# A change to a kernel

A Trainium2 kernel in Tile. Each change is traced through the code before it is run; then its result is given, and at the end why.

## The inputs

From the reference program:

~~~python
D_MODEL = 1024
BATCH = 1
SEQ = 512
DEPTH = 2
GRID_W = 64
CTX_LEN = 256
D_FF = 2816
GLA_HEADS = 4
GLA_DK = 64
GLA_DV = 128
GLA_QK = GLA_HEADS * GLA_DK
GLA_V = GLA_HEADS * GLA_DV
GLA_RANK = 16
GLA_TAU = 16.0
GLA_CHUNK = 64
MLA_HEADS = 4
MLA_D_NOPE = 128
MLA_D_ROPE = 64
MLA_D_V = 128
MLA_D_CQ = 384
MLA_D_CKV = 128
MLA_SCALE = (MLA_D_NOPE + MLA_D_ROPE) ** -0.5
NA_HEADS = 16
NA_HEAD_DIM = 64
NA_KH = 8
NA_KW = 16
ROPE_BASE = 10000.0
Q_BLOCK = 128
EPS = 1e-6
N_EVEN = (DEPTH + 1) // 2
N_ODD = DEPTH // 2
ALPHA = (2 * DEPTH) ** 0.25
BETA = (8 * DEPTH) ** -0.25
EVEN_SIZES = (GLA_QK, GLA_QK, GLA_V, GLA_V, GLA_RANK, GLA_RANK, MLA_D_CQ, MLA_D_CKV, MLA_D_ROPE)
EVEN_OUT_IN = GLA_V + MLA_HEADS * MLA_D_V
NA_WIDTH = NA_HEADS * NA_HEAD_DIM
kernel_name = 'hybrid_gla_mla_natten_macaron_deepnorm'
_drawn_inputs = setup_inputs
def setup_inputs(seed: int = 0) -> dict:
    key = jax.random.key(seed)
    it = iter(list(jax.random.split(key, 32)))
    nrm = lambda shape, scale: jax.random.normal(next(it), shape, jnp.float32) * scale
    D = D_MODEL
    gate_base = jnp.tile(jnp.concatenate([jnp.zeros((2 * D,), jnp.float32), jnp.ones((D,), jnp.float32)]), 3)
    return {
        'x': nrm((BATCH, SEQ, D), 1.0),
        'c': nrm((BATCH, D), 1.0),
        'ctx': nrm((BATCH, CTX_LEN, D), 1.0),
        'c_ctx': nrm((D,), 1.0),
        'ada_w': nrm((DEPTH, D, 9 * D), 0.5 * D ** -0.5),
        'ada_b': gate_base + nrm((DEPTH, 9 * D), 0.02),
        'ffn1_w_in': nrm((DEPTH, D, 2 * D_FF), D ** -0.5),
        'ffn1_w_out': nrm((DEPTH, D_FF, D), BETA * D_FF ** -0.5),
        'ffn2_w_in': nrm((DEPTH, D, 2 * D_FF), D ** -0.5),
        'ffn2_w_out': nrm((DEPTH, D_FF, D), BETA * D_FF ** -0.5),
        'even_w_in': nrm((N_EVEN, D, sum(EVEN_SIZES)), D ** -0.5),
        'gla_wg2_f': nrm((N_EVEN, GLA_RANK, GLA_QK), GLA_RANK ** -0.5),
        'gla_bg_f': nrm((N_EVEN, GLA_QK), 0.5),
        'gla_wg2_b': nrm((N_EVEN, GLA_RANK, GLA_QK), GLA_RANK ** -0.5),
        'gla_bg_b': nrm((N_EVEN, GLA_QK), 0.5),
        'gla_norm_g': 1.0 + nrm((N_EVEN, GLA_DV), 0.02),
        'mla_q_norm_g': 1.0 + nrm((N_EVEN, MLA_D_CQ), 0.02),
        'mla_kv_norm_g': 1.0 + nrm((N_EVEN, MLA_D_CKV), 0.02),
        'mla_w_uq': nrm((N_EVEN, MLA_D_CQ, MLA_HEADS * (MLA_D_NOPE + MLA_D_ROPE)), MLA_D_CQ ** -0.5),
        'mla_w_ukv': nrm((N_EVEN, MLA_D_CKV, MLA_HEADS * (MLA_D_NOPE + MLA_D_V)), MLA_D_CKV ** -0.5),
        'even_w_out': nrm((N_EVEN, EVEN_OUT_IN, D), BETA * EVEN_OUT_IN ** -0.5),
        'na_w_in': nrm((N_ODD, D, 3 * NA_WIDTH), D ** -0.5),
        'na_rpb': nrm((N_ODD, NA_HEADS, 2 * NA_KH - 1, 2 * NA_KW - 1), 0.5),
        'na_w_out': nrm((N_ODD, NA_WIDTH, D), BETA * NA_WIDTH ** -0.5),
    }
def setup_inputs(seed=0):
    import zlib
    import numpy as np
    out = dict(_drawn_inputs(seed))
    spreads = {}
    factors = {'gla_wg2_f': 2.762,
     'gla_wg2_b': 2.682,
     'gla_norm_g': 8.0,
     'mla_q_norm_g': 8.0,
     'mla_kv_norm_g': 8.0,
     'na_rpb': 4.718}
    for name, (base, spread) in spreads.items():
        noise = np.random.default_rng([zlib.crc32(name.encode()), seed]).standard_normal(out[name].shape)
        drawn = base * np.exp(spread * noise) if base else spread * noise
        out[name] = __import__('jax').numpy.asarray(drawn.astype(out[name].dtype))
    for name, factor in factors.items():
        out[name] = (out[name] * factor).astype(out[name].dtype)
    return out
~~~

## The kernel

This version passes the check below.

~~~python
from contextlib import ExitStack
import numpy as np
import concourse.bass as bass
import concourse.tile as tile
from concourse import mybir
from concourse.masks import make_identity
F32 = mybir.dt.float32
F32R = mybir.dt.float32r
BF16 = mybir.dt.bfloat16
U8 = mybir.dt.uint8
AF = mybir.ActivationFunctionType
ALU = mybir.AluOpType
AX = mybir.AxisListType
D = 1024
S = 512
CTX = 256
GRID_W = 64
ROWS = S // GRID_W
DFF = 2816
NF = DFF // 128
KT = D // 128
ALPHA = 4 ** 0.25
EPS = 1e-6
TAU = 16.0
LEVELS = (64, 32, 16, 8, 4, 2, 1)
LAT = (0, 1, 2, 3)
CTXT = (4, 5)
ALLT = (4, 5, 0, 1, 2, 3)
NEG = -1e30
class Net:
    def __init__(self, tc, a, es):
        self.tc, self.nc, self.a = tc, tc.nc, a
        nc = self.nc
        pool = lambda n, bufs=1, space=None: es.enter_context(
            tc.tile_pool(name=n, bufs=bufs, space=space) if space is not None else tc.tile_pool(name=n, bufs=bufs))
        self.const = pool("const")
        self.small = pool("small", 4)
        self.wp = pool("wp", 3)
        self.xp = pool("xp", 1)
        self.ps = pool("ps", 1, bass.MemoryType.PSUM)
        self.dram = pool("dram", 1, bass.MemoryType.DRAM)
        self.n, self.eo = 0, False
        c = self.const
        self.ident = c.tile([128, 128], F32, name="ident")
        make_identity(nc, self.ident)
        self.neghalf = c.tile([128, 8], F32, name="neghalf")
        nc.vector.memset(self.neghalf, -0.5)
        self.mod = [[c.tile([128, 72], F32, name=f"mod{l}{w}") for w in range(2)] for l in range(2)]
        self.adab = c.tile([128, 144], F32, name="adab")
        nc.scalar.dma_start(self.adab, a["ada_b"])
        scales = self.adab.rearrange("p (l g c k) -> p (l g) c k", l=2, g=3, c=3)[:, :, 1]
        nc.vector.tensor_scalar_add(scales, scales, 1.0)
        self.sil = c.tile([128, 2, 1024], F32, name="sil")
        nc.scalar.dma_start(self.sil, a["cvec"])
        nc.scalar.activation(self.sil, self.sil, AF.Silu)
        self.x = {}
        for i in ALLT:
            src = a["x"][i * 128:(i + 1) * 128] if i < 4 else a["ctx"][(i - 4) * 128:(i - 3) * 128]
            self.x[i] = self.X(name="x")
            nc.gpsimd.dma_start(self.x[i], src)
        self.xd = self.dram.tile([6, 128, 1024], F32, name="xd")
    def loadconst(self):
        nc, a, c = self.nc, self.a, self.const
        ld = lambda n, shape, dt=F32: (lambda t: (nc.scalar.dma_start(t, a[n]), t)[1])(c.tile(shape, dt, name=n))
        self.tri = ld("tri", [128, 256])
        self.swp = ld("swp", [128, 384])
        self.wg = ld("wg", [33, 512])
        self.gn = ld("gn", [128, 128])
        self.qkg = ld("qkg", [128, 4])
        self.mask = c.tile([128, 7, 128], U8, name="mask")
        nc.gpsimd.tensor_copy(self.mask, self.raw(a["mask"], 896)[:, :896].rearrange("p (l t) -> p l t", l=7))
    def nm(self, s):
        self.n += 1
        return f"{s}_{self.n}"
    def T(self, pool, tag, bufs, shape, dt=F32, name=None):
        return pool.tile(list(shape), dt, tag=tag, bufs=bufs, name=self.nm(name or tag))
    def X(self, shape=(128, 1024), dt=F32, name="x"):
        return self.T(self.xp, "X", 6, shape, dt, name)
    def XA(self, shape=(128, 2, 512), dt=F32R, name="xa"):
        return self.T(self.xp, "XA", 8, shape, dt, name)
    def XB(self, shape=(128, 2, 256), dt=F32R, name="xb"):
        return self.T(self.xp, "XB", 8, shape, dt, name)
    def t2(self, shape=(128, 512), dt=F32, name="t2"):
        return self.T(self.xp, "t2", 2, shape, dt, name)
    def MM(self):
        return self.T(self.ps, "mm", 2, [128, 1024])
    def OP(self):
        return self.T(self.ps, "op", 2, [128, 512])
    def OQ(self):
        return self.T(self.ps, "oq", 2, [128, 512])
    def EO(self):
        self.eo = not self.eo
        return self.OP() if self.eo else self.OQ()
    def sm(self, w, name="s"):
        return self.small.tile([128, w], F32, tag=f"{name}{w}", name=self.nm(name))
    def raw(self, src, cols=1024):
        t = self.T(self.wp, "raw", 3, [128, 1024])
        self.nc.sync.dma_start(t[:, :cols], src)
        return t
    def weight(self, src, cols=1024, pool=None, tag="wi", bufs=4):
        t = self.raw(src, cols)
        pool = pool or self.wp
        h = self.T(pool, tag + "H", bufs, [128, 1024], F32R)
        l = self.T(pool, tag + "L", bufs, [128, 1024], F32R)
        self.nc.scalar.copy(h[:, :cols], t[:, :cols])
        self.nc.vector.tensor_sub(l[:, :cols], t[:, :cols], h[:, :cols].bitcast(F32))
        return h, l
    def mm3(self, out, w, x, start, stop):
        mm = self.nc.tensor.matmul
        mm(out, lhsT=w[0], rhs=x[0], start=start, stop=False)
        mm(out, lhsT=w[0], rhs=x[1], start=False, stop=False)
        self.last = mm(out, lhsT=w[1], rhs=x[0], start=False, stop=stop).ins
    def hl(self, h, l, src):
        self.nc.scalar.copy(h, src)
        self.nc.vector.tensor_sub(l, src, h.bitcast(F32))
    def ada(self, l, j, who=(0, 1)):
        nc = self.nc
        t = self.raw(self.a["ada_w"][l, j])
        for w in who:
            junk = self.T(self.small, "junk", 1, [128, 1024], BF16)
            m = self.mod[l][w]
            nc.vector.tensor_tensor_reduce(out=junk, in0=t, in1=self.sil[:, w], scale=1.0,
                                           scalar=self.adab[:, l * 72 + j:l * 72 + j + 1],
                                           op0=ALU.mult, op1=ALU.add, accum_out=m[:, j:j + 1])
            if j in (23, 71):
                nc.vector.tensor_scalar_mul(m[:, j - 7:j + 1], m[:, j - 7:j + 1], 0.5)
    def ada_jobs(self, l, lo, hi):
        for j in range(lo, hi):
            yield (l, j, (0,)) if l == 1 and j >= 40 else (l, j, (0, 1))
    def gate_row(self, l, chunk, w, pool):
        nc = self.nc
        g = self.T(pool, "gate", 2, [128, 1024])
        for half in range(2):
            ps = self.EO()
            cb = self.t2(name="gcb")
            for k in range(4):
                col = chunk * 8 + half * 4 + k
                cbk = cb[:, k * 128:(k + 1) * 128]
                nc.vector.tensor_copy(cbk, self.mod[l][w][:, col:col + 1].to_broadcast([128, 128]))
                nc.tensor.matmul(ps[:, k * 128:(k + 1) * 128], lhsT=cbk, rhs=self.ident, start=True, stop=True)
            nc.scalar.copy(g[:, half * 512:(half + 1) * 512], ps)
        return g
    def layer_norm(self, x):
        nc = self.nc
        st = self.sm(12, "bst").rearrange("p (a b) -> p a b", a=2)
        for h in range(2):
            nc.vector.bn_stats(st[:, h], x[:, h * 512:(h + 1) * 512])
        mv = self.sm(2, "mv")
        nc.vector.bn_aggr(mv, st)
        r = self.rsqrt(mv[:, 1:2], 1.0)
        nb = self.sm(1, "nb")
        nc.vector.tensor_scalar(nb, mv[:, 0:1], r, -1.0, op0=ALU.mult, op1=ALU.mult)
        nc.scalar.activation(x, x, AF.Identity, bias=nb, scale=r)
    def rsqrt(self, v, scale):
        nc = self.nc
        w = v.shape[-1]
        e = self.sm(w, "rse")
        nc.gpsimd.tensor_scalar(e, v, scale, EPS, op0=ALU.mult, op1=ALU.add)
        r = self.sm(w, "rsr")
        nc.gpsimd.tensor_tensor(r, e, self.neghalf[:, :w], op=ALU.pow)
        return r
    def feature_tile(self, src, k, lat, mods=None, perm=False, bank=None):
        nc = self.nc
        tiles = LAT if lat else CTXT
        n = 128 * len(tiles)
        ps = (bank or self.EO)()
        for j, i in enumerate(tiles):
            nc.tensor.transpose(ps[:, j * 128:(j + 1) * 128], src(i), self.ident)
        hl = (self.XA if lat else self.XB)(name="xT")
        if mods is None:
            self.hl(hl[:, 0], hl[:, 1], ps[:, :n])
            return hl
        t = self.t2(name="fmt")[:, :n]
        l, w, sh = mods
        m = self.mod[l][w]
        kw = dict(func=AF.Identity, scale=m[:, (sh + 1) * 8 + k:(sh + 1) * 8 + k + 1],
                  bias=m[:, sh * 8 + k:sh * 8 + k + 1])
        if perm:
            v = ps.rearrange("p (r c) -> p r c", r=ROWS)
            nc.scalar.activation(t[:, 64:].rearrange("p (c r) -> p r c", r=ROWS), v[:, :, :56], **kw)
            nc.scalar.activation(t[:, :64].rearrange("p (c r) -> p r c", r=ROWS), v[:, :, 56:], **kw)
        else:
            nc.scalar.activation(t, ps[:, :n], **kw)
        self.hl(hl[:, 0], hl[:, 1], t)
        return hl
    def feature_major(self, lat, mods, perm=False):
        x = self.x
        return [self.feature_tile(lambda i: x[i][:, k * 128:(k + 1) * 128], k, lat, mods, perm) for k in range(KT)]
    def ffn(self, l, which, with_ctx, jobs=(), first=None):
        with self.tc.tile_pool(name=self.nm("ffn"), bufs=1) as fp:
            self.ffn_body(fp, l, which, with_ctx, list(jobs), first)
    def ffn_body(self, fp, l, which, with_ctx, jobs, first):
        nc, a = self.nc, self.a
        sh = 0 if which == 1 else 6
        win, wout = a[f"ffn{which}_w_in"][l], a[f"ffn{which}_w_out"][l]
        xc, xl = [], []
        tiles = ALLT if with_ctx else LAT
        gates = {}
        groups, f = [], 0
        for g in (2, 2, 3, 3, 3, 3, 3, 3):
            groups.append(list(range(f, f + g)))
            f += g
        hT, wo = {}, {}
        x = self.x
        def feature(k, lat):
            (xl if lat else xc).append(self.feature_tile(lambda i: x[i][:, k * 128:(k + 1) * 128], k, lat, (l, 0 if lat else 1, sh),
                                                           bank=self.OP if with_ctx else None))
        def glu(g, u, n):
            sg = self.T(fp, "sg", 2, [128, 512])[:, :n]
            nc.scalar.activation(sg, g, AF.Silu)
            nc.vector.tensor_mul(sg, u, sg)
            hl = self.T(fp, f"hT{n}", 4, [128, 2, n], F32R)
            self.hl(hl[:, 0], hl[:, 1], sg)
            return hl
        def weights(f):
            w = [self.weight(win[f, hk]) for hk in range(2)]
            return lambda k, gu: [p[:, (k % 4) * 256 + gu * 128:(k % 4) * 256 + gu * 128 + 128] for p in w[k // 4]]
        def part(ws, k, gu, ps, lat, mixed=False):
            n = 512 if lat else 256
            t = (xl if lat else xc)[k]
            self.mm3(ps[:, gu * n:(gu + 1) * n], ws(k, gu), (t[:, 0], t[:, 1]),
                     k == 0 and not (mixed and gu), k == KT - 1 and not (mixed and not gu))
        def act(f, pc, pl):
            hT[f] = {}
            if with_ctx:
                hT[f]["c"] = glu(pc[:, :256], pc[:, 256:], 256)
            hT[f]["l"] = glu(pl[:, :512], pl[:, 512:], 512)
            wo[f] = self.weight(wout[f], 1024, fp, "wo", 3)
        def start(fs):
            ws = [weights(f) for f in fs] if not first else None
            pc = [self.OQ() for f in fs] if with_ctx else [None] * len(fs)
            pl = [self.MM() for f in fs]
            for part_lat in ((None,) if first else (False, True)):
                for k in range(KT):
                    if first:
                        first(k)
                    for lat in (False, True):
                        if (part_lat is None or lat == part_lat) and (lat or with_ctx):
                            feature(k, lat)
                    if ws is None:
                        ws = [weights(f) for f in fs]
                    for lat in (False, True):
                        if (part_lat is None or lat == part_lat) and (lat or with_ctx):
                            for n in range(len(fs)):
                                for gu in range(2):
                                    part(ws[n], k, gu, (pl if lat else pc)[n], lat, not lat)
            for n, f in enumerate(fs):
                act(f, pc[n], pl[n])
            for i in tiles:
                nc.gpsimd.tensor_scalar(x[i], x[i], ALPHA, 0.0, op0=ALU.mult, op1=ALU.add)
        def inproj(f):
            ws = weights(f)
            pc = None
            if with_ctx:
                pc = self.OQ()
                for gu in range(2):
                    for k in range(KT):
                        part(ws, k, gu, pc, False)
            pl = self.MM()
            for gu in range(2):
                for k in range(KT):
                    part(ws, k, gu, pl, True)
            act(f, pc, pl)
        def outproj(gi):
            fs = groups[gi]
            if not gates:
                with self.tc.issue_after(self.last):
                    gates["l"] = self.gate_row(l, sh + 2, 0, fp)
                    if with_ctx:
                        gates["c"] = self.gate_row(l, sh + 2, 1, fp)
            for i in tiles:
                for half in range(2):
                    ps = self.EO()
                    for n, f in enumerate(fs):
                        h = hT[f]["l"] if i < 4 else hT[f]["c"]
                        o = (i % 4) * 128
                        hs = [h[:, p, o:o + 128] for p in range(2)]
                        self.mm3(ps, hs, [p[:, half * 512:(half + 1) * 512] for p in wo[f]], n == 0, n == len(fs) - 1)
                    hv = slice(half * 512, (half + 1) * 512)
                    t = self.T(fp, "y", 2, [128, 512])
                    nc.vector.tensor_mul(t, ps, gates["l" if i < 4 else "c"][:, hv])
                    eng = nc.gpsimd if gi < len(groups) - 1 else nc.vector
                    eng.tensor_add(self.x[i][:, hv], self.x[i][:, hv], t)
                if gi == len(groups) - 1:
                    self.layer_norm(self.x[i])
        per = -(-(len(jobs) - 8) // (NF - 2))
        pend = None
        for gi, fs in enumerate(groups):
            if gi == 0:
                start(fs)
            for f in fs:
                if gi:
                    inproj(f)
                for _ in range(8 if f == 0 else 0 if f == 1 else per):
                    if jobs:
                        self.ada(*jobs.pop(0))
                if pend is not None:
                    outproj(pend)
                    pend = None
            pend = gi
        outproj(pend)
    def tokpart(self, tl, tc_, k, i):
        t, o = (tl, i * 128) if i < 4 else (tc_, (i - 4) * 128)
        return [t[k][:, p, o:o + 128] for p in range(2)]
    def feat_product(self, parts, tl, tc_, ks):
        ps = self.MM()
        for lo, n, t in ((0, 512, tl), (512, 256, tc_)):
            for j, k in enumerate(ks):
                self.mm3(ps[:, lo:lo + n], parts[j], (t[k][:, 0], t[k][:, 1]), j == 0, j == len(ks) - 1)
        return ps[:, :768]
    def token_major(self, src, tl, tc_, evac, tiles):
        acc = {}
        big = None
        for n, i in enumerate(tiles):
            if i < 4:
                if i % 2 == 0:
                    big = self.MM()
                acc[i] = big[:, (i % 2) * 512:(i % 2) * 512 + 512]
            else:
                acc[i] = self.OQ()
        for c in range(4):
            w = self.weight(src[c])
            for i in tiles:
                for kk in range(2):
                    k = 2 * c + kk
                    self.mm3(acc[i], self.tokpart(tl, tc_, k, i), [p[:, kk * 512:(kk + 1) * 512] for p in w],
                             k == 0, k == KT - 1)
        for i in tiles:
            evac(i, acc[i])
    def token_major_last(self, src, tl, tc_, evac, tiles):
        w = [self.weight(src[c]) for c in range(4)]
        for i in tiles:
            ps = self.EO()
            for k in range(KT):
                self.mm3(ps, self.tokpart(tl, tc_, k, i), [p[:, (k % 2) * 512:(k % 2) * 512 + 512] for p in w[k // 2]],
                         k == 0, k == KT - 1)
            evac(i, ps)
    def spill(self, tiles):
        for i in tiles:
            self.nc.gpsimd.dma_start(self.xd[i], self.x[i])
        self.x = {}
    def mixer_out(self, src, tl, tc_, l, tiles):
        nc = self.nc
        with self.tc.tile_pool(name=self.nm("mo"), bufs=1) as mp:
            with self.tc.issue_after(self.last):
                gates = {0: self.gate_row(l, 5, 0, mp)}
                if tc_ is not None:
                    gates[1] = self.gate_row(l, 5, 1, mp)
            y = {}
            def evac(half):
                def f(i, ps):
                    if half == 0:
                        y[i] = self.X(name="x")
                    hv = slice(half * 512, (half + 1) * 512)
                    nc.vector.tensor_mul(y[i][:, hv], ps, gates[i // 4][:, hv])
                    if half:
                        xr = self.raw(self.xd[i])
                        nc.vector.scalar_tensor_tensor(y[i], xr, ALPHA, y[i], op0=ALU.mult, op1=ALU.add)
                        self.layer_norm(y[i])
                        self.x[i] = y[i]
                return f
            self.token_major(src[0], tl, tc_, evac(0), tiles)
            self.token_major_last(src[1], tl, tc_, evac(1), tiles)
    def even(self):
        nc, a, tc = self.nc, self.a, self.tc
        xc = self.feature_major(False, (0, 1, 3))
        xl = self.feature_major(True, (0, 0, 3))
        self.spill(ALLT)
        with tc.tile_pool(name="ev", bufs=1) as ep:
            sr = {i: self.T(ep, "sr", 6, [128, 512]) for i in range(6)}
            kr = (self.T(ep, "krl", 1, [128, 2, 512], F32R), self.T(ep, "krc", 1, [128, 2, 256], F32R))
            with tc.tile_pool(name="gla", bufs=1) as gp:
                T3 = lambda name: self.T(gp, "T3", 14, [128, 768], F32, name)
                def fm(m):
                    w = self.weight(a["even_fm"][m])
                    return self.feat_product([[p[:, k * 128:(k + 1) * 128] for p in w] for k in range(KT)], xl, xc, range(KT))
                lr = T3("lrkr")
                nc.scalar.copy(lr, fm(4))
                nc.vector.memset(lr[32:33, :], 1.0)
                bc = self.gla_gates(gp, lr, T3, sr)
                q, k = [], []
                for p in range(2):
                    t = T3("gq")
                    nc.scalar.mul(t, fm(p), 64 ** -0.5)
                    q.append(t)
                    t = T3("gk")
                    nc.scalar.copy(t, fm(2 + p))
                    k.append(t)
                self.rope_key(lr, T3, kr)
                att = [self.gla_levels(T3, q[p], k[p], bc[p]) for p in range(2)]
                cn = [self.X([128, 2, 512], name="cn") for _ in range(3)]
                cn = {i: cn[i // 2][:, i % 2] for i in range(6)}
                def evac_c(i, ps):
                    nc.scalar.copy(cn[i], ps)
                    ss = self.sm(2, "ss")
                    sq = self.t2(name="sq")
                    nc.scalar.activation(sq[:, :384], ps[:, :384], AF.Square, accum_out=ss[:, 0:1])
                    nc.scalar.activation(sq[:, 384:], ps[:, 384:], AF.Square, accum_out=ss[:, 1:2])
                    rq = self.rsqrt(ss[:, 0:1], 1.0 / 384)
                    rk = self.rsqrt(ss[:, 1:2], 1.0 / 128)
                    nc.vector.tensor_scalar_mul(cn[i][:, :384], cn[i][:, :384], rq)
                    nc.vector.tensor_scalar_mul(cn[i][:, 384:], cn[i][:, 384:], rk)
                v = [self.X([128, 2, 512], name="gv") for _ in range(3)]
                v = {i: v[i // 2][:, i % 2] for i in range(6)}
                self.token_major(a["even_tm"][0], xl, xc, lambda i, ps: nc.scalar.copy(v[i], ps), ALLT)
                gnb = self.gn.unsqueeze(1).to_broadcast([128, 4, 128])
                def evac_r(i, ps):
                    nc.scalar.activation(sr[i], ps, AF.Silu)
                    s4 = sr[i].rearrange("p (h d) -> p h d", h=4)
                    nc.gpsimd.tensor_mul(s4, s4, gnb)
                self.token_major(a["even_tm"][1], xl, xc, evac_r, ALLT)
                for p in range(2):
                    self.gla_out(gp, T3, p, q[p], k[p], bc[p], att[p], v, sr)
                self.token_major(a["even_tm"][2], xl, xc, evac_c, ALLT)
            with tc.tile_pool(name="mla", bufs=1) as mp:
                om = self.mla(mp, cn, kr)
                tc_ = [self.feature_tile(lambda i: sr[i][:, kk * 128:(kk + 1) * 128], kk, False) for kk in range(4)]
                tl = [self.feature_tile(lambda i: sr[i][:, kk * 128:(kk + 1) * 128], kk, True) for kk in range(4)]
                for h in range(4):
                    t = self.XB(name="xT")
                    self.hl(t[:, 0], t[:, 1], om[h][:, 512:])
                    tc_.append(t)
                    t = self.XA(name="xT")
                    self.hl(t[:, 0], t[:, 1], om[h][:, :512])
                    tl.append(t)
        self.mixer_out(a["even_out"], tl, tc_, 0, ALLT)
    def rope_key(self, lrkr, T3, kr):
        nc = self.nc
        ps = self.MM()
        for lo, n in ((0, 512), (512, 256)):
            nc.tensor.matmul(ps[:, lo:lo + n], lhsT=self.swp[64:128, 128:256], rhs=lrkr[64:128, lo:lo + n],
                             start=True, stop=True)
        t = T3("krt")
        nc.scalar.copy(t, ps[:, :768])
        self.rope(t, kr)
    def rope(self, t, dst):
        nc = self.nc
        sw = self.OP()
        nc.tensor.matmul(sw, lhsT=self.swp[:, 0:128], rhs=t[:, :512], start=True, stop=True)
        cs = self.raw(self.a["cossin"])
        m = self.t2(name="rp")
        nc.vector.tensor_mul(m, sw, cs[:, 512:])
        nc.vector.tensor_mul(t[:, :512], t[:, :512], cs[:, :512])
        nc.vector.tensor_add(t[:, :512], t[:, :512], m)
        self.hl768(t, dst)
    def hl768(self, t, dst):
        for d, lo, n in ((dst[0], 0, 512), (dst[1], 512, 256)):
            self.hl(d[:, 0], d[:, 1], t[:, lo:lo + n])
        return dst
    def gla_gates(self, gp, lr, T3, tmp):
        nc = self.nc
        bc = [[T3("gb") for d in range(2)] for p in range(2)]
        mn, e = {}, tmp
        for i in range(6):
            ps = self.OP()
            nc.tensor.matmul(ps, lhsT=lr[0:33, i * 128:(i + 1) * 128], rhs=self.wg[0:33, :], start=True, stop=True)
            nc.scalar.activation(e[i], ps, AF.Abs)
            mn[i] = self.X([128, 512], name="gmin")
            nc.vector.tensor_scalar_min(mn[i], ps, 0.0)
            nc.scalar.activation(e[i], e[i], AF.Exp, scale=-1.0)
        for i in range(6):
            nc.scalar.activation(e[i], e[i], AF.Ln, bias=1.0)
            nc.vector.tensor_sub(mn[i], mn[i], e[i])
            cp = self.OP()
            for p in range(2):
                for d in range(2):
                    c = (p * 2 + d) * 128
                    nc.tensor.matmul(cp[:, c:c + 128], lhsT=mn[i][:, d * 256 + p * 128:d * 256 + p * 128 + 128],
                                     rhs=self.tri[:, d * 128:(d + 1) * 128], start=True, stop=True)
            for p in range(2):
                for d in range(2):
                    c = (p * 2 + d) * 128
                    nc.any.tensor_copy(bc[p][d][:, i * 128:(i + 1) * 128], cp[:, c:c + 128])
        return bc
    def gla_levels(self, T3, q, k, bc):
        nc = self.nc
        b, c = bc
        blk = lambda t, w: t.rearrange("p (n t) -> p n t", t=w)
        att = [T3("att").rearrange("p (c t) -> p c t", t=128) for _ in range(2)]
        for lev, h in enumerate((0,) + LEVELS):
            if h == 0:
                se, me = k, q
            else:
                w = 2 * h
                se, me = T3("se"), T3("me")
                nb = 768 // w
                rb = blk(b, w)[:, :, h - 1:h].to_broadcast([128, nb, h])
                rc = blk(c, w)[:, :, h:h + 1].to_broadcast([128, nb, h])
                s_, m_, b_, c_ = blk(se, w), blk(me, w), blk(b, w), blk(c, w)
                nc.vector.tensor_sub(s_[:, :, :h], rb, b_[:, :, :h])
                nc.vector.tensor_sub(s_[:, :, h:], rc, c_[:, :, h:])
                nc.vector.tensor_sub(m_[:, :, :h], c_[:, :, :h], rc)
                nc.vector.tensor_sub(m_[:, :, h:], b_[:, :, h:], rb)
                nc.scalar.activation(se, se, AF.Exp)
                nc.scalar.activation(me, me, AF.Exp)
                nc.gpsimd.tensor_mul(se, se, k)
                nc.gpsimd.tensor_mul(me, me, q)
            for lo, n in ((0, 4), (4, 2)):
                for s in range(2):
                    rows = slice(s * 64, (s + 1) * 64)
                    ps = self.OP()
                    for i in range(lo, lo + n):
                        tok = slice(i * 128, (i + 1) * 128)
                        nc.tensor.matmul(ps[:, (i - lo) * 128:(i - lo + 1) * 128], lhsT=se[rows, tok], rhs=me[rows, tok],
                                         start=True, stop=True)
                    src = ps[:, :n * 128].rearrange("p (c t) -> p c t", t=128)
                    dst = att[s][:, lo:lo + n]
                    if h == 0:
                        nc.scalar.copy(dst, src)
                    else:
                        nc.vector.copy_predicated(dst, self.mask[:, lev - 1].unsqueeze(1).to_broadcast([128, n, 128]), src)
        return att
    def gla_out(self, gp, T3, p, q, k, bc, att, v, sr):
        nc = self.nc
        order = ((4, 5, 0, 1, 2, 3), (5, 4, 3, 2, 1, 0))
        blk = lambda t: t.rearrange("p (n t) -> p n t", t=128)
        qe, st = [], [{}, {}]
        for d in range(2):
            t = bc[d]
            at = 127 if d == 0 else 0
            kd = T3("kd")
            nc.vector.tensor_sub(blk(kd), blk(t)[:, :, at:at + 1].to_broadcast([128, 6, 128]), blk(t))
            nc.scalar.activation(t, t, AF.Exp)
            dec = self.sm(6, "dec")
            nc.vector.tensor_copy(dec, blk(t)[:, :, at])
            nc.gpsimd.tensor_mul(t, t, q)
            qe.append(t)
            nc.scalar.activation(kd, kd, AF.Exp)
            nc.vector.tensor_mul(kd, kd, k)
            prev = None
            for n, i in enumerate(order[d][:5]):
                tp = self.OP()
                nc.tensor.transpose(tp[:, :128], kd[:, i * 128:(i + 1) * 128], self.ident)
                kt = self.T(gp, "kt", 2, [128, 128])
                nc.scalar.copy(kt, tp[:, :128])
                up = self.OP()
                for s in range(2):
                    nc.tensor.matmul(up[s * 64:(s + 1) * 64, :128], lhsT=kt[:, s * 64:(s + 1) * 64],
                                     rhs=v[i][:, (2 * p + s) * 128:(2 * p + s + 1) * 128], start=True, stop=True)
                s_new = self.T(gp, "st", 11, [128, 128])
                if prev is None:
                    nc.vector.tensor_copy(s_new, up[:, :128])
                else:
                    nc.vector.scalar_tensor_tensor(s_new, prev, dec[:, i:i + 1], up[:, :128], op0=ALU.mult, op1=ALU.add)
                prev = s_new
                st[d][order[d][n + 1]] = s_new
        for lo, n in ((0, 4), (4, 2)):
            for s in range(2):
                rows = slice(s * 64, (s + 1) * 64)
                hd = slice((2 * p + s) * 128, (2 * p + s + 1) * 128)
                ps = self.OP()
                for i in range(lo, lo + n):
                    tok = slice(i * 128, (i + 1) * 128)
                    inter = [(d, st[d][i]) for d in range(2) if i in st[d]]
                    out = ps[:, (i - lo) * 128:(i - lo + 1) * 128]
                    nc.tensor.matmul(out, lhsT=att[s][:, i], rhs=v[i][:, hd], start=True, stop=not inter)
                    for m, (d, state) in enumerate(inter):
                        nc.tensor.matmul(out, lhsT=qe[d][rows, tok], rhs=state[rows, :], start=False, stop=m == len(inter) - 1)
                ss = self.sm(n, "gss")
                for i in range(lo, lo + n):
                    junk = self.T(gp, "kt", 2, [128, 128])
                    nc.scalar.activation(junk, ps[:, (i - lo) * 128:(i - lo + 1) * 128], AF.Square,
                                         accum_out=ss[:, i - lo:i - lo + 1])
                r = self.rsqrt(ss, 1.0 / 128)
                for i in range(lo, lo + n):
                    nc.vector.scalar_tensor_tensor(sr[i][:, hd], ps[:, (i - lo) * 128:(i - lo + 1) * 128],
                                                   r[:, i - lo:i - lo + 1], sr[i][:, hd], op0=ALU.mult, op1=ALU.mult)
    def mla(self, mp, cn, kr):
        nc, a = self.nc, self.a
        cl, cc = [], []
        for kk in range(4):
            for lat in (False, True):
                tiles = LAT if lat else CTXT
                n = 128 * len(tiles)
                ps = self.OP()
                for j, i in enumerate(tiles):
                    nc.tensor.transpose(ps[:, j * 128:(j + 1) * 128], cn[i][:, kk * 128:(kk + 1) * 128], self.ident)
                t = self.t2(name="ct")[:, :n]
                nc.scalar.activation(t, ps[:, :n], AF.Copy, scale=self.qkg[:, kk:kk + 1])
                dst = (self.XA if lat else self.XB)(name="cT")
                (cl if lat else cc).append(dst)
                nc.vector.tensor_copy(dst[:, 0], t)
                nc.vector.tensor_sub(dst[:, 1], t, dst[:, 0].bitcast(F32))
        wq = [self.weight(a["uq"][kk], 768, None, "wi") for kk in range(3)]
        wkv = self.weight(a["ukv"])
        qr = []
        for r in range(2):
            ps = self.feat_product([[p[:, 512 + r * 128:512 + (r + 1) * 128] for p in wq[kk]] for kk in range(3)], cl, cc, (0, 1, 2))
            t = self.T(mp, "e", 5, [128, 768])
            nc.scalar.copy(t, ps)
            qr.append((self.XA(), self.XB()))
            self.rope(t, qr[r])
        scale = 192 ** -0.5
        om = []
        def products(h):
            qn, kn = [self.hl768(self.feat_product(pt, cl, cc, ks),
                                 (self.X([128, 2, 512], F32R), self.T(mp, "qkc", 4, [128, 2, 256], F32R)))
                      for pt, ks in (([[p[:, h * 128:(h + 1) * 128] for p in wq[kk]] for kk in range(3)], (0, 1, 2)),
                                     ([[p[:, h * 128:(h + 1) * 128] for p in wkv]], (3,)))]
            vp = self.MM()
            for i in range(6):
                self.mm3(vp[:, i * 128:(i + 1) * 128], self.tokpart(cl, cc, 3, i), [p[:, 512 + h * 128:512 + (h + 1) * 128] for p in wkv],
                         True, True)
            v = [self.T(mp, "v", 4, [128, 768], F32R) for _ in range(2)]
            self.hl(v[0], v[1], vp[:, :768])
            return qn, kn, v
        def scores(h, qn, kn):
            rows = slice((h % 2) * 64, (h % 2) * 64 + 64)
            es = {}
            for i in ALLT:
                lat = i < 4
                nk = 768 if lat else 256
                sp = self.MM()
                spans = ((0, 0, 512), (1, 512, 256)) if lat else ((1, 0, 256),)
                part, off = (0, i * 128) if lat else (1, (i - 4) * 128)
                for pt, lo, n in spans:
                    out = sp[:, lo:lo + n]
                    self.mm3(out, [qn[part][:, x, off:off + 128] for x in range(2)], (kn[pt][:, 0], kn[pt][:, 1]), True, False)
                    self.mm3(out, [qr[h // 2][part][rows, x, off:off + 128] for x in range(2)],
                             (kr[pt][rows, 0], kr[pt][rows, 1]), False, True)
                e = self.T(mp, "e", 5, [128, 768]) if lat else self.T(mp, "ec", 2, [128, 256])
                mx = self.sm(1, "mx")
                nc.vector.reduce_max(out=mx, in_=sp[:, :nk], axis=AX.X)
                nm = self.sm(1, "nm")
                nc.vector.tensor_scalar_mul(nm, mx, -scale)
                sm = self.sm(1, "sum")
                nc.scalar.activation(e, sp[:, :nk], AF.Exp, bias=nm, scale=scale, accum_out=sm)
                ri = self.sm(1, "rinv")
                nc.vector.reciprocal(ri, sm)
                nc.vector.tensor_scalar_mul(e, e, ri)
                es[i] = e
            return es
        def values(h, v, es):
            o = self.T(mp, "om", 4, [128, 768])
            for tiles, ks, lo in ((CTXT, CTXT, 512), (LAT, LAT + CTXT, 0)):
                n = len(tiles) * 128
                op = self.OQ()
                for j, kt in enumerate(ks):
                    tp = self.OP()
                    for m, i in enumerate(tiles):
                        nc.tensor.transpose(tp[:, m * 128:(m + 1) * 128], es[i][:, j * 128:(j + 1) * 128], self.ident)
                    pt = self.XA(name="pT")
                    self.hl(pt[:, 0, :n], pt[:, 1, :n], tp[:, :n])
                    self.mm3(op[:, :n], [t[:, kt * 128:(kt + 1) * 128] for t in v], (pt[:, 0, :n], pt[:, 1, :n]),
                             j == 0, j == len(ks) - 1)
                nc.scalar.copy(o[:, lo:lo + n], op[:, :n])
            om.append(o)
        cur = products(0)
        for h in range(4):
            es = scores(h, cur[0], cur[1])
            nxt = products(h + 1) if h < 3 else None
            values(h, cur[2], es)
            cur = nxt
        return om
    def odd(self):
        nc, a = self.nc, self.a
        xc = self.feature_major(False, (1, 1, 3))
        xl = self.feature_major(True, (1, 0, 3), True)
        self.spill(LAT)
        with self.tc.tile_pool(name="na", bufs=1) as mp:
            o = [self.T(mp, "oT", 8, [128, 512]) for _ in range(8)]
            vq = {}
            def vproj(qd):
                w = [self.weight(a["na_v"][qd, c]) for c in range(2)]
                v = [self.X([128, 2, 2, 256], F32R, name="nv") for _ in range(3)]
                v = {i: v[i // 2][:, i % 2] for i in range(6)}
                for tiles in (CTXT, LAT):
                    ps = self.MM()
                    for n, i in enumerate(tiles):
                        for k in range(KT):
                            self.mm3(ps[:, n * 256:(n + 1) * 256], self.tokpart(xl, xc, k, i),
                                     [p[:, (k % 4) * 256:(k % 4) * 256 + 256] for p in w[k // 4]], k == 0, k == KT - 1)
                        self.hl(v[i][:, 0], v[i][:, 1], ps[:, n * 256:(n + 1) * 256])
                vq[qd] = v
            def qkproj(hp):
                w = self.weight(a["na_fm"][hp])
                ps = self.MM()
                for k in range(KT):
                    self.mm3(ps[:, :512], [p[:, k * 128:(k + 1) * 128] for p in w], (xl[k][:, 0], xl[k][:, 1]), k == 0, k == KT - 1)
                q = self.T(mp, "q", 2, [128, 2, 512], F32R)
                qs = self.t2(name="qs")
                nc.scalar.mul(qs, ps[:, :512], 64 ** -0.5)
                self.hl(q[:, 0], q[:, 1], qs)
                q3 = self.T(mp, "q3", 2, [128, 2, 128], F32R)
                nc.vector.tensor_copy(q3[:, :, :64], q[:, :, 448:].bitcast(F32))
                nc.vector.tensor_copy(q3[:, :, 64:], q[:, :, :64].bitcast(F32))
                w = self.weight(a["na_fm"][8 + hp])
                ps = self.feat_product([[p[:, k * 128:(k + 1) * 128] for p in w] for k in range(KT)], xl, xc, range(KT))
                kk = self.hl768(ps, (self.T(mp, "kl", 2, [128, 2, 512], F32R), self.T(mp, "kc", 2, [128, 2, 256], F32R)))
                return q, q3, kk[0], kk[1]
            cur, bias, pts = {}, {}, {}
            def scores(hp, i, s):
                q, q3, kl, kc = cur[hp]
                rows = slice(s * 64, (s + 1) * 64)
                if i == 0:
                    bias[hp, s] = self.raw(a["na_bias"][hp * 2 + s], 768)
                qh = [q[rows, x, 64 + i * 128:192 + i * 128] for x in range(2)] if i < 3 else [q3[rows, x] for x in range(2)]
                sp = self.OP()
                if i < 3:
                    self.mm3(sp[:, 0:256], qh, [kl[rows, x, i * 128:i * 128 + 256] for x in range(2)], True, True)
                else:
                    self.mm3(sp[:, 0:128], qh, [kl[rows, x, 384:512] for x in range(2)], True, True)
                    self.mm3(sp[:, 128:256], qh, [kl[rows, x, 0:128] for x in range(2)], True, True)
                self.mm3(sp[:, 256:512], qh, [kc[rows, x] for x in range(2)], True, True)
                var = (0, 1, 1, 2)[i]
                e = self.T(mp, "e", 4, [128, 512])
                mx = self.sm(2, "nmx")
                nc.vector.tensor_tensor_reduce(out=e[:, :256], in0=sp[:, :256], in1=bias[hp, s][:, var * 256:(var + 1) * 256],
                                               scale=1.0, scalar=NEG, op0=ALU.add, op1=ALU.max, accum_out=mx[:, 0:1])
                nc.vector.reduce_max(out=mx[:, 1:2], in_=sp[:, 256:], axis=AX.X)
                nm = self.sm(1, "nm")
                nc.vector.tensor_scalar(nm, mx[:, 0:1], mx[:, 1:2], -1.0, op0=ALU.max, op1=ALU.mult)
                su = self.sm(2, "nsu")
                nc.scalar.activation(e[:, :256], e[:, :256], AF.Exp, bias=nm, scale=1.0, accum_out=su[:, 0:1])
                nc.scalar.activation(e[:, 256:], sp[:, 256:], AF.Exp, bias=nm, scale=1.0, accum_out=su[:, 1:2])
                ri = self.sm(1, "nri")
                nc.vector.tensor_add(ri, su[:, 0:1], su[:, 1:2])
                nc.vector.reciprocal(ri, ri)
                nc.vector.tensor_scalar_mul(e, e, ri)
                return e
            def turn(hp, i, s, e):
                if s == 0:
                    pts[hp, i] = self.T(mp, "pt", 2, [128, 2, 4, 2, 128], F32R)
                pt = pts[hp, i]
                tp = self.OQ()
                for j in range(4):
                    nc.tensor.transpose(tp[:, j * 128:(j + 1) * 128], e[:, j * 128:(j + 1) * 128], self.ident)
                self.hl(pt[:, 0, :, s], pt[:, 1, :, s], tp.rearrange("p (j t) -> p j t", j=4))
            def values(hp, i):
                v, pt = vq[hp // 2], pts[hp, i]
                op = self.OQ()
                for j, kt in enumerate((i, (i + 1) % 4, 4, 5)):
                    self.mm3(op[:, :256], [v[kt][:, x, (hp % 2) * 128:(hp % 2) * 128 + 128] for x in range(2)],
                             [pt[:, x, j].rearrange("p s t -> p (s t)") for x in range(2)], j == 0, j == 3)
                for s in range(2):
                    rows = slice(s * 64, (s + 1) * 64)
                    src = op[rows, s * 128:(s + 1) * 128].rearrange("p (c r) -> p c r", r=ROWS)
                    nc.scalar.copy(o[hp][rows].rearrange("p (r c) -> p c r", r=ROWS)[:, i * 16:(i + 1) * 16], src)
            vproj(0)
            cur[0] = qkproj(0)
            units = [(hp, i, s) for hp in range(8) for i in range(4) for s in range(2)]
            es = {}
            for n in range(len(units) + 3):
                if n < len(units):
                    hp, i, s = units[n]
                    es[n] = scores(hp, i, s)
                    if i == 3 and s and hp < 7:
                        if hp % 2:
                            vproj(hp // 2 + 1)
                        cur[hp + 1] = qkproj(hp + 1)
                if 2 <= n < len(units) + 2:
                    turn(*units[n - 2], es.pop(n - 2))
                if n >= 3 and units[n - 3][2]:
                    values(*units[n - 3][:2])
            self.x = {}
            tl = []
            for hp in range(8):
                t = self.XA(name="xT")
                self.hl(t[:, 0], t[:, 1], o[hp])
                tl.append(t)
        self.mixer_out(a["na_out"], tl, None, 1, LAT)
    def run(self, out):
        nc = self.nc
        def first(k):
            self.ada(0, k)
            self.ada(0, 8 + k)
        self.ffn(0, 1, True, self.ada_jobs(0, 16, 72), first)
        self.loadconst()
        self.even()
        self.ffn(0, 2, True, self.ada_jobs(1, 0, 72))
        self.ffn(1, 1, True)
        self.odd()
        self.ffn(1, 2, False)
        for i in LAT:
            nc.sync.dma_start(out[i * 128:(i + 1) * 128], self.x[i])
def build(tc, a, out):
    with ExitStack() as es:
        Net(tc, a, es).run(out)
def layout(inp):
    f = np.float32
    C = np.ascontiguousarray
    d = {}
    d["x"] = C(inp["x"][0])
    d["ctx"] = C(inp["ctx"][0])
    cv = np.stack([np.asarray(inp["c"][0]), np.asarray(inp["c_ctx"])])
    d["cvec"] = C(np.broadcast_to(cv[None], (128, 2, D)))
    d["ada_w"] = C(np.swapaxes(inp["ada_w"], 1, 2).reshape(2, 72, 128, D))
    d["ada_b"] = C(inp["ada_b"].reshape(144, 128).T)
    for n in (1, 2):
        w = inp[f"ffn{n}_w_in"].reshape(2, 2, 4, 128, 2, NF, 128)
        d[f"ffn{n}_w_in"] = C(w.transpose(0, 5, 1, 3, 2, 4, 6).reshape(2, NF, 2, 128, 1024))
        d[f"ffn{n}_w_out"] = C(inp[f"ffn{n}_w_out"].reshape(2, NF, 128, 1024))
    def feat(w):
        return w.reshape(KT, 128, w.shape[1] // 128, 128).transpose(2, 1, 0, 3).reshape(-1, 128, 1024)
    def tok(w):
        return w.reshape(4, 2, 128, w.shape[1] // 512, 512).transpose(3, 0, 2, 1, 4).reshape(-1, 4, 128, 1024)
    dei = np.concatenate([np.arange(0, 64, 2), np.arange(1, 64, 2)])
    w = inp["even_w_in"][0]
    lrkr = np.concatenate([w[:, 1536:1568], np.zeros((D, 32), f), w[:, 2080:2144][:, dei]], 1)
    d["even_fm"] = C(feat(np.concatenate([w[:, :512], lrkr], 1)))
    d["even_tm"] = C(tok(np.concatenate([w[:, 512:1536], w[:, 1568:2080]], 1)))
    d["even_out"] = C(tok(inp["even_w_out"][0]))
    uq = inp["mla_w_uq"][0].reshape(384, 4, 192)
    uq = np.concatenate([uq[:, :, :128].reshape(384, 512), uq[:, :, 128:][:, :, dei].reshape(384, 256)], 1)
    d["uq"] = C(uq.reshape(3, 128, 768))
    ukv = inp["mla_w_ukv"][0].reshape(128, 4, 2, 128)
    d["ukv"] = C(ukv.transpose(0, 2, 1, 3).reshape(128, 1024))
    wg = np.zeros((33, 512), f)
    wg[0:16, :256] = inp["gla_wg2_f"][0]
    wg[16:32, 256:] = inp["gla_wg2_b"][0]
    wg[32, :256] = inp["gla_bg_f"][0]
    wg[32, 256:] = inp["gla_bg_b"][0]
    d["wg"] = wg
    d["gn"] = C(np.broadcast_to(inp["gla_norm_g"][0][None], (128, 128)))
    d["qkg"] = C(np.concatenate([inp["mla_q_norm_g"][0].reshape(3, 128), inp["mla_kv_norm_g"][0].reshape(1, 128)]).T)
    w = inp["na_w_in"][0]
    d["na_fm"] = C(feat(w[:, :2048]))
    d["na_v"] = C(w[:, 2048:].reshape(2, 4, 128, 4, 256).transpose(3, 0, 2, 1, 4).reshape(4, 2, 128, 1024))
    d["na_out"] = C(tok(inp["na_w_out"][0]))
    rpb = inp["na_rpb"][0].reshape(16, -1)
    rpb = np.concatenate([rpb, np.full((16, 1), NEG, f)], 1)
    idx = np.zeros((3, 128, 256), np.int64)
    for vi, (qb, kb) in enumerate((((0, 1), (7, 0, 1, 2)), ((2, 3), (1, 2, 3, 4)), ((6, 7), (5, 6, 7, 0)))):
        place = lambda blocks: [(b * 8 + c, r) for b in blocks for c in range(8) for r in range(8)]
        for qi, (c, r) in enumerate(place(qb)):
            start = min(max(c - 8, 0), GRID_W - 16)
            for ki, (c2, r2) in enumerate(place(kb)):
                ok = start <= c2 < start + 16
                idx[vi, qi, ki] = (r2 - r + 7) * 31 + (c2 - c + 15) if ok else 15 * 31
    d["na_bias"] = C(rpb[:, idx].transpose(0, 2, 1, 3).reshape(16, 128, 768))
    j = np.arange(128)
    d["tri"] = C(np.concatenate([(j[:, None] <= j[None]), (j[:, None] >= j[None])], 1).astype(f) / f(TAU))
    mask = np.stack([(j[:, None] // (2 * h) == j[None] // (2 * h)) & (j[:, None] // h != j[None] // h) for h in LEVELS], 1)
    d["mask"] = C(mask.reshape(128, 896).astype(f))
    r = j % 64
    other = np.where(r < 32, r + 32, r - 32)
    swp = np.zeros((128, 384), f)
    swp[(j // 64) * 64 + other, j] = 1
    swp[64 + r, 128 + j] = 1
    d["swp"] = swp
    t = np.arange(S)
    inv = (f(10000.0) ** (-np.arange(16, dtype=f) / f(16))).astype(f)
    ang = np.concatenate([(t // GRID_W).astype(f)[:, None] * inv, (t % GRID_W).astype(f)[:, None] * inv], 1).T
    cos, sin = np.cos(ang), np.sin(ang)
    d["cossin"] = C(np.concatenate([np.tile(cos, (4, 1)), np.tile(np.concatenate([-sin, sin]), (2, 1))], 1).astype(f))
    return d
def kernel(**inputs):
    import concourse.bacc as bacc
    from concourse.bass_utils import run_bass_kernel_spmd
    arrays = layout({k: np.asarray(v) for k, v in inputs.items()})
    nc = bacc.Bacc("TRN2", target_bir_lowering=False, num_devices=1)
    named = {f"in_{k}_dram": v for k, v in arrays.items()}
    aps = {k: nc.dram_tensor(f"in_{k}_dram", v.shape, mybir.dt.from_np(v.dtype), kind="ExternalInput").ap()
           for k, v in arrays.items()}
    out = nc.dram_tensor("out_0_dram", (S, D), F32, kind="ExternalOutput").ap()
    with tile.TileContext(nc) as tc:
        build(tc, aps, out)
    r = run_bass_kernel_spmd(nc, [named], core_ids=[0])
    return r.results[0]["out_0_dram"].reshape(1, S, D)
~~~

## The check

Each version is built for the chip and then run in the instruction-level simulator with its race detector on. The run must end, and the outputs must be finite and agree with the reference within bounds. A version can fail by a data race, a semaphore race, a deadlock, NaN or inf, wrong values, a read of memory that it has not written, or a refusal by the build. The simulator fills memory that was never written with NaN and refuses most reads of bytes that still belong to an earlier tile. Tile gives a tile its slot at its first write; tiles of one tag take their slots in the order in which the code first writes them, while other ready work may be reordered; a deadlock over slots is found when the kernel is built.

## Change 1, to the kernel above

~~~diff
--- before.py
+++ after.py
@@ -45,7 +45,8 @@
         make_identity(nc, self.ident)
         self.neghalf = c.tile([128, 8], F32, name="neghalf")
         nc.vector.memset(self.neghalf, -0.5)
-        self.mod = [[c.tile([128, 72], F32, name=f"mod{l}{w}") for w in range(2)] for l in range(2)]
+        self.modt = [c.tile([128, 2, 72], F32, name=f"mod{l}") for l in range(2)]
+        self.mod = [[t[:, w] for w in range(2)] for t in self.modt]
         self.adab = c.tile([128, 144], F32, name="adab")
         nc.scalar.dma_start(self.adab, a["ada_b"])
         scales = self.adab.rearrange("p (l g c k) -> p (l g) c k", l=2, g=3, c=3)[:, :, 1]
@@ -53,6 +54,9 @@
         self.sil = c.tile([128, 2, 1024], F32, name="sil")
         nc.scalar.dma_start(self.sil, a["cvec"])
         nc.scalar.activation(self.sil, self.sil, AF.Silu)
+        self.silT = c.tile([128, 8, 2], F32, name="silT")
+        nc.scalar.dma_start(self.silT, a["cvecT"].rearrange("p (k w) -> p k w", w=2))
+        nc.scalar.activation(self.silT, self.silT, AF.Silu)
         self.x = {}
         for i in ALLT:
             src = a["x"][i * 128:(i + 1) * 128] if i < 4 else a["ctx"][(i - 4) * 128:(i - 3) * 128]
@@ -118,15 +122,28 @@
         t = self.raw(self.a["ada_w"][l, j])
         for w in who:
             junk = self.T(self.small, "junk", 1, [128, 1024], BF16)
-            m = self.mod[l][w]
-            nc.vector.tensor_tensor_reduce(out=junk, in0=t, in1=self.sil[:, w], scale=1.0,
-                                           scalar=self.adab[:, l * 72 + j:l * 72 + j + 1],
-                                           op0=ALU.mult, op1=ALU.add, accum_out=m[:, j:j + 1])
-            if j in (23, 71):
-                nc.vector.tensor_scalar_mul(m[:, j - 7:j + 1], m[:, j - 7:j + 1], 0.5)
+            nc.vector.tensor_tensor_reduce(out=junk, in0=t, in1=self.sil[:, w], scale=1.0, scalar=0.0,
+                                           op0=ALU.mult, op1=ALU.add, accum_out=self.mod[l][w][:, j:j + 1])
+    def ada_pe(self, l, j, src):
+        t = self.raw(src)
+        ps = self.OP()
+        for k in range(KT):
+            self.nc.tensor.matmul(ps[:, :2], lhsT=t[:, k * 128:(k + 1) * 128], rhs=self.silT[:, k], start=k == 0, stop=k == KT - 1)
+        self.nc.scalar.copy(self.modt[l][:, :, j], ps[:, :2])
+    def bias(self, l, lo, hi, n=2):
+        nc = self.nc
+        m = self.modt[l][:, :n, lo:hi]
+        nc.vector.tensor_add(m, m, self.adab[:, l * 72 + lo:l * 72 + hi].unsqueeze(1).to_broadcast([128, n, hi - lo]))
+        if lo // 8 in (2, 8):
+            nc.vector.tensor_scalar_mul(m, m, 0.5)
     def ada_jobs(self, l, lo, hi):
         for j in range(lo, hi):
-            yield (l, j, (0,)) if l == 1 and j >= 40 else (l, j, (0, 1))
+            n = 1 if l == 1 and j >= 40 else 2
+            def job(j=j, n=n):
+                self.ada(l, j, range(n))
+                if j % 8 == 7:
+                    self.bias(l, j - 7, j + 1, n)
+            yield job
     def gate_row(self, l, chunk, w, pool):
         nc = self.nc
         g = self.T(pool, "gate", 2, [128, 1024])
@@ -293,7 +310,7 @@
                     inproj(f)
                 for _ in range(8 if f == 0 else 0 if f == 1 else per):
                     if jobs:
-                        self.ada(*jobs.pop(0))
+                        jobs.pop(0)()
                 if pend is not None:
                     outproj(pend)
                     pend = None
@@ -762,8 +779,13 @@
     def run(self, out):
         nc = self.nc
         def first(k):
-            self.ada(0, k)
+            if k % 2:
+                self.ada(0, k)
+            else:
+                self.ada_pe(0, k, self.a["ada_n"][k // 2])
             self.ada(0, 8 + k)
+            pair = self.modt[0][:, :, k:k + 9:8]
+            nc.vector.tensor_add(pair, pair, self.adab[:, k:k + 9:8].unsqueeze(1).to_broadcast([128, 2, 2]))
         self.ffn(0, 1, True, self.ada_jobs(0, 16, 72), first)
         self.loadconst()
         self.even()
@@ -785,6 +807,8 @@
     cv = np.stack([np.asarray(inp["c"][0]), np.asarray(inp["c_ctx"])])
     d["cvec"] = C(np.broadcast_to(cv[None], (128, 2, D)))
     d["ada_w"] = C(np.swapaxes(inp["ada_w"], 1, 2).reshape(2, 72, 128, D))
+    d["cvecT"] = C(cv.reshape(2, 8, 128).transpose(2, 1, 0).reshape(128, 16))
+    d["ada_n"] = C(inp["ada_w"][0, :, :1024].reshape(8, 128, 8, 128).transpose(2, 1, 0, 3)[::2].reshape(4, 128, 1024))
     d["ada_b"] = C(inp["ada_b"].reshape(144, 128).T)
     for n in (1, 2):
         w = inp[f"ffn{n}_w_in"].reshape(2, 2, 4, 128, 2, NF, 128)
~~~

### Trace

1. Hunks in order.
   - `self.modt`: two const tiles [128, 2, 72]; `self.mod[l][w]` become views `t[:, w]`.
   - `silT`: const tile [128, 8, 2], loaded on the scalar queue from `cvecT`, then Silu in place.
   - `ada`: the reduce starts at 0.0 instead of the bias column; the halving leaves.
   - `ada_pe`: a `raw` slot, one `op` bank, eight fp32 matmuls with N=2, a ScalarE copy into `modt`.
   - `bias`: an add of `adab` over eight columns, with the 0.5 for chunks 2 and 8.
   - `ada_jobs`: yields closures; `ffn_body` calls them.
   - `first(k)`: even k on TensorE, odd k on VectorE, then a `pair` add.
   - `layout`: `cvecT` and `ada_n`.

2. Views. Does indexing `t[:, w]` before any write break the slot assignment? `cn = {i: cn[i // 2][:, i % 2] ...}` makes views of unwritten tiles in the same manner, and the first write through a view gives the slot. The names `mod0` and `mod1` differ, so the two tiles do not share a slot. Later slices such as `m[:, sh * 8 + k:sh * 8 + k + 1]` are [128, 1], as before.

3. `silT` values. `cv.reshape(2, 8, 128).transpose(2, 1, 0)` gives element [p, k, w] = cv[w, 128k+p]; flattened to 16 columns and split as `(k w)`, w=2, it is recovered unchanged. `silT[:, k]` is a [128, 2] moving operand with unit step. It is written by DMA and Silu in the constructor, before the first matmul.

4. `ada_n` values. `ada_w[0, :, :1024].reshape(8, 128, 8, 128)` has axes (kd, p, jc, m); the transpose makes (jc, p, kd, m), `[::2]` keeps jc = 0, 2, 4, 6, and the final shape is (4, 128, 1024). For k=0 `a["ada_n"][0]` is jc 0; for k=2 index 1 is jc 2; for k=6 index 3 is jc 6. The slice `t[:, k*128:(k+1)*128]` is K=p by M=m, so the product lands at partition m with W[128kd+p, 128j+m]·sil[128kd+p, w] summed over p and kd. The VectorE path's `ada_w` rows j, m hold the same weights. The values agree up to fp32 rounding.

5. `ada_pe` accumulation. The matmuls run k=0..7 with `start=k == 0`; all eight target `ps[:, :2]`. Only this group uses that OP bank, so its `first_mm` clears nobody else's partial sum. The Trainium skill's PSUM page gives that flag to the first matmul of an accumulation chain, and here it carries it. The copy writes 4-byte SBUF elements from [128, 2] to `modt[l][:, :, j]`, two elements 72 apart; shapes agree.

6. PSUM slots. Could the extra OP allocation starve during `start`? There, `pc` holds both `oq` slots and `pl` holds both `mm` slots, while `feature` uses `bank=self.OP if with_ctx`, which is `op`. For k=0 the sequence is the ada_pe bank, the context feature bank, the latent feature bank over two slots. Each is released by a ScalarE read: the copy, or the activation in `feature_tile`. The copy depends only on its matmuls. The feature activation depends on the `pair` add, which depends on that copy and on `ada`; none waits for a later OP tile. No circle.

7. `raw` slots. Previously each `first(k)` took two of three; now also two. At k=2 the TensorE consumer comes in the code after the `part` matmuls of k=1, whose weights have already been loaded into `wiH`/`wiL` (four slots for two f's, two halves). Those come from raws requested earlier. The code order and slot order run the same way, so this closes.

8. Bias in `first`. k=0: columns `0:9:8` are 0 and 8; k=3: 3 and 11; k=7: `7:16:8` gives 7 and 15. Both values of w have been written, either by `ada` with default `(0, 1)` or by the copy. `adab` columns 8..15 carry the +1 from `scales`. The broadcast is [128, 2] to [128, 2, 2]. Each column is biased exactly once, since the jobs start at 16. `feature(k, lat)` comes after `first(k)` and reads columns k and 8+k, so it sees the biased values; Tile derives the DVE and ACT orderings from the accesses.

9. Jobs. Does late closure binding corrupt j? `def job(j=j, n=n)` fixes both. For layer 0, jobs 16..71 number 56; f=0 runs 16..23 and the last calls `bias(0, 16, 24)`, with `lo // 8` = 2, hence the half. The gate row in the first `outproj` comes after those eight. `per` is ceil(48/20)=3, covering 48 in 16 turns. For layer 1, 72 jobs give per=4, 8+80 enough. At 40 the switch to n=1 falls on a chunk boundary, so `modt[1][:, :1, lo:hi]` never reads the unwritten w=1 columns. Chunk 8 (64..71) is halved as before.

10. Reduce with `scalar=0.0`. The scalar is the initial value of the add, as the old code used it for the bias; a float there already occurs as `scalar=NEG`. Bias is then added separately: before, (bias + sum)·0.5; now the same.

11. Space, in bytes per partition; small tiles assumed rounded to 32. Const before: 512+32+1152+576+8192+1024+1536+2048+512+32+896 = 16512. `wp` 12288+32768 = 45056. `xp` 24576+32768+16384+4096 = 77824. `small`: junk 2048 plus four bufs of about 672 = 4736. Inner maximum is `ev` 18432 with `mla` 15360+2048+8192+12288+12288 = 50176, total 68608. Sum 212736; the old four mods and the new two are both 1152. `silT` adds 64: 212800. The skill's SBUF page gives roughly 208 KiB, so only a small margin remains; without rounding more remains. `ev`+`gla` is 68096 and `ffn` 65536, both lower.

12. Operand rules. The new VectorE adds take SBUF inputs starting at partition 0, so both are in one quadrant; ScalarE reads PSUM; TensorE writes PSUM. The step-8 slice is ordinary NumPy-like indexing, two elements, last inside 72.

13. Weighing. No fault was found. The riskiest new access is the ScalarE write of a `modt` column later modified by the VectorE `pair` add and read by the feature activation; it is closed by `nc.vector.tensor_add(pair, pair, ...)` at the end of `first(k)`, before `feature`. The residual risks are the narrow SBUF margin and the stepped slice. The forecast is that the version passes.

Verdict before the run: it passes the check (chance of passing: 88 in 100).

### Result

The version passed the check.

## Why change 1 passed

A near version read memory that it had not written, or went out of bounds:

~~~text
RuntimeError: Attempt to read data for sbuf tensor mod1_80 (id: 9) accessed memory that's partially uninitialized
~~~

From that version to this one:

~~~diff
--- before.py
+++ after.py
@@ -131,15 +131,18 @@
             self.nc.tensor.matmul(ps[:, :2], lhsT=t[:, k * 128:(k + 1) * 128], rhs=self.silT[:, k], start=k == 0, stop=k == KT - 1)
         self.nc.scalar.copy(self.modt[l][:, :, j], ps[:, :2])
-    def bias(self, l, lo, hi):
-        nc = self.nc
-        m = self.modt[l][:, :, lo:hi]
-        nc.vector.tensor_add(m, m, self.adab[:, l * 72 + lo:l * 72 + hi].unsqueeze(1).to_broadcast([128, 2, hi - lo]))
+    def bias(self, l, lo, hi, n=2):
+        nc = self.nc
+        m = self.modt[l][:, :n, lo:hi]
+        nc.vector.tensor_add(m, m, self.adab[:, l * 72 + lo:l * 72 + hi].unsqueeze(1).to_broadcast([128, n, hi - lo]))
         if lo // 8 in (2, 8):
             nc.vector.tensor_scalar_mul(m, m, 0.5)
     def ada_jobs(self, l, lo, hi):
         for j in range(lo, hi):
-            yield lambda j=j: self.ada(l, j, (0,) if l == 1 and j >= 48 else (0, 1))
-            if j % 8 == 7:
-                yield lambda j=j: self.bias(l, j - 7, j + 1)
+            n = 1 if l == 1 and j >= 40 else 2
+            def job(j=j, n=n):
+                self.ada(l, j, range(n))
+                if j % 8 == 7:
+                    self.bias(l, j - 7, j + 1, n)
+            yield job
     def gate_row(self, l, chunk, w, pool):
         nc = self.nc
~~~

The easiest break is layer 1's context half, which `ada` stops writing near the end. `ada_jobs` sets `n = 1 if l == 1 and j >= 40 else 2`; each job writes only `range(n)` and, on the eighth column, calls `self.bias(l, j - 7, j + 1, n)`, whose `m = self.modt[l][:, :n, lo:hi]` covers exactly the halves written. 40 is a multiple of 8, so no chunk mixes the two counts.

The near version wrote `(0,) if l == 1 and j >= 48 else (0, 1)` but its `bias` always took `self.modt[l][:, :, lo:hi]`. From `bias(1, 48, 56)` on, the add read w=1 columns that nothing had written. The message names `mod1` as partially uninitialized, which fits: half of that slice was written. The rule is from the check and the message: a read of never-written SBUF by an instruction such as this add is refused.

Leaving w=1 columns 40 to 71 unwritten is harmless later: `odd` reads context chunks 3 and 4 (24 to 39), calls `mixer_out` with `None` for the context, and `ffn(1, 2, False)` takes no context. The other new path is also closed: `first(k)` writes both halves of columns k and 8+k before the `pair` add, and `feature` follows it.

On a chip. No chip run of this version is shown, and a pass in the simulator leaves that open.

The trace in hindsight. The forecast was right. Step 9 decided it: the default arguments `j=j, n=n`, the chunk boundary at 40, and `modt[1][:, :1, lo:hi]` never touching unwritten w=1 columns, which is the very fault of the near version. The pass settles the doubts left in step 13: the build accepted the SBUF total, recounted as 212800 bytes against about 208 KiB with only a small margin left, and the stepped slice `k:k+9:8`. Step 11's rounding of small tiles to 32 bytes was an assumption; the sum fits with it.

To carry over. When a per-column bias is moved out of the producing instruction into one add over a whole chunk, check that the add covers only the halves that were written, and that the column where the written set shrinks falls on a chunk boundary.
